# A change to a kernel

A Trainium2 kernel in raw Bass. Each change is traced through the code before it is run; then its result is given, and at the end why.

## The inputs

From the reference program:

~~~python
D_MODEL = 1024
BATCH = 1
SEQ = 256
DEPTH = 2
CHUNK = 64
Q_BLOCK = 128
HEAD_DIM = 64
A_HEADS = 8
A_KV_HEADS = 2
A_WINDOW = 128
A_WINDOW_CHUNKS = A_WINDOW // CHUNK
B_HEADS = 8
FORGET_BIAS_INIT = 2.0
C_HEADS = D_MODEL // (2 * HEAD_DIM)
A_Q = A_HEADS * HEAD_DIM
A_KV = A_KV_HEADS * HEAD_DIM
B_W = B_HEADS * HEAD_DIM
EVEN_IN = A_Q + 2 * A_KV + 3 * B_W + B_HEADS
EVEN_MIX = A_Q + B_W
C_QK = 2 * C_HEADS * HEAD_DIM
C_V = C_HEADS * 2 * HEAD_DIM
ODD_IN = 2 * C_QK + C_V
D_FF = 2816
N_EXPERTS = 8
TOP_K = 2
D_FF_EXPERT = 3584
MOE_BLOCK = 256
N_EVEN = (DEPTH + 1) // 2
N_ODD = DEPTH // 2
ALPHA = (2.0 * DEPTH) ** 0.25
BETA = (8.0 * DEPTH) ** -0.25
LN_EPS = 1e-5
RMS_EPS = 1e-5
NEG_INF = -1e30
kernel_name = "hybrid_swa_fox_diffattn_moe_deepnorm"
_drawn_inputs = setup_inputs
def setup_inputs(seed: int = 0) -> dict:
    key = jax.random.key(seed)
    ks = iter(jax.random.split(key, 32))
    def nrm(shape, scale):
        return scale * jax.random.normal(next(ks), shape, jnp.float32)
    D = D_MODEL
    return {
        "x": nrm((BATCH, SEQ, D), 1.0),
        "e_w_in": nrm((N_EVEN, D, EVEN_IN), D ** -0.5),
        "e_b_forget": FORGET_BIAS_INIT + nrm((N_EVEN, B_HEADS), 0.1),
        "e_sinks": nrm((N_EVEN, A_HEADS), 0.5),
        "e_w_out": nrm((N_EVEN, EVEN_MIX, D), BETA * EVEN_MIX ** -0.5),
        "e_ln1_g": 1.0 + nrm((N_EVEN, D), 0.02),
        "e_ln1_b": nrm((N_EVEN, D), 0.02),
        "e_w_gate": nrm((N_EVEN, D, D_FF), D ** -0.5),
        "e_w_up": nrm((N_EVEN, D, D_FF), D ** -0.5),
        "e_w_down": nrm((N_EVEN, D_FF, D), BETA * D_FF ** -0.5),
        "e_ln2_g": 1.0 + nrm((N_EVEN, D), 0.02),
        "e_ln2_b": nrm((N_EVEN, D), 0.02),
        "o_w_in": nrm((N_ODD, D, ODD_IN), D ** -0.5),
        "o_lambda_q1": nrm((N_ODD, HEAD_DIM), 0.1),
        "o_lambda_k1": nrm((N_ODD, HEAD_DIM), 0.1),
        "o_lambda_q2": nrm((N_ODD, HEAD_DIM), 0.1),
        "o_lambda_k2": nrm((N_ODD, HEAD_DIM), 0.1),
        "o_subln_g": 1.0 + nrm((N_ODD, 2 * HEAD_DIM), 0.02),
        "o_w_out": nrm((N_ODD, C_V, D), BETA * C_V ** -0.5),
        "o_ln1_g": 1.0 + nrm((N_ODD, D), 0.02),
        "o_ln1_b": nrm((N_ODD, D), 0.02),
        "o_w_router": nrm((N_ODD, D, N_EXPERTS), D ** -0.5),
        "o_w_gate": nrm((N_ODD, N_EXPERTS, D, D_FF_EXPERT), D ** -0.5),
        "o_w_up": nrm((N_ODD, N_EXPERTS, D, D_FF_EXPERT), D ** -0.5),
        "o_w_down": nrm((N_ODD, N_EXPERTS, D_FF_EXPERT, D), BETA * D_FF_EXPERT ** -0.5),
        "o_ln2_g": 1.0 + nrm((N_ODD, D), 0.02),
        "o_ln2_b": nrm((N_ODD, D), 0.02),
    }
def setup_inputs(seed=0):
    import zlib
    import numpy as np
    out = dict(_drawn_inputs(seed))
    spreads = {}
    factors = {'e_b_forget': 64.0,
     'e_sinks': 8.0,
     'o_lambda_q1': 3.264,
     'o_lambda_k1': 5.007,
     'o_lambda_q2': 3.233,
     'o_lambda_k2': 4.407,
     'o_subln_g': 7.521,
     'o_ln2_g': 7.793,
     'o_ln2_b': 7.844}
    for name, (base, spread) in spreads.items():
        noise = np.random.default_rng([zlib.crc32(name.encode()), seed]).standard_normal(out[name].shape)
        drawn = base * np.exp(spread * noise) if base else spread * noise
        out[name] = __import__('jax').numpy.asarray(drawn.astype(out[name].dtype))
    for name, factor in factors.items():
        out[name] = (out[name] * factor).astype(out[name].dtype)
    return out
~~~

## The kernel

This version passes the check below. Parts that the changes do not touch are left out, as marked.

~~~python
from contextlib import ExitStack
import numpy as np
import concourse.bass as bass
from concourse import mybir
ALU = mybir.AluOpType
ACT = mybir.ActivationFunctionType
AX_X = mybir.AxisListType.X
F32 = mybir.dt.float32
F32R = mybir.dt.float32r
I32 = mybir.dt.int32
P = 128
D = 1024
TOK = 256
TB = TOK // P
KT = D // P
CHUNK = 64
DH = 64
HEADS = 8
A_Q, A_KV, B_W = 512, 128, 512
D_FF = 2816
N_EXP = 8
D_FFE = 3584
ALPHA = 4.0 ** 0.25
EPS = 1e-5
LAMBDA_INIT = 0.8 - 0.6 * float(np.exp(-0.3))
BIG = 3.0e38
UNIT = 2048
FC = D_FF // 256
EC = D_FFE // 512
U_IN_E, U_OUT, U_FFN, U_IN_O = 10, 4, 3 * FC, 12
K_OUT_E = U_IN_E
K_FFN = K_OUT_E + U_OUT
K_IN_O = K_FFN + U_FFN
K_OUT_O = K_IN_O + U_IN_O
N_DENSE = K_OUT_O + U_OUT
PER_EXP = 6 * EC
SPLIT_AHEAD = 3
N_MOE = N_EXP * PER_EXP
N_PASS0 = N_MOE + SPLIT_AHEAD
DENSE_SLOTS = 7
SLOTS = 14
assert N_DENSE % DENSE_SLOTS == 0 and PER_EXP % SLOTS == 0
assert N_DENSE % SPLIT_AHEAD == 0 and PER_EXP % SPLIT_AHEAD == 0
FFN_ORDER = []
for _c in range(FC):
    FFN_ORDER += [("gate", _c), ("up", _c)] + ([("down", _c - 1)] if _c else [])
FFN_ORDER.append(("down", FC - 1))
EXP_ORDER = []
for _c in range(EC):
    EXP_ORDER += [("gate", _c, 0), ("gate", _c, 1), ("up", _c, 0), ("up", _c, 1)]
    if _c:
        EXP_ORDER += [("down", _c - 1, 0), ("down", _c - 1, 1)]
EXP_ORDER += [("down", EC - 1, 0), ("down", EC - 1, 1)]
C_ID, C_TRI, C_QS, C_IOTA, C_REV, C_END = 0, 128, 384, 388, 516, 524
BIAS_W = 384
B_A, B_B, B_C, B_END = 0, 384, 768, 1152
GROUPS = [("A", 0, 0), ("A", 1, 0), ("B", 0, 0), ("B", 1, 0),
          ("C", 0, 0), ("C", 0, 1), ("C", 1, 0), ("C", 1, 1)]
TR_BEFORE = [0]
for _kind, _qblk, _map in GROUPS:
    TR_BEFORE.append(TR_BEFORE[-1] + (2 * (_qblk + 1) if _kind != "C" or _map == 1 else 0))
WARM_START, WARM_FIRST, WARM_NORM, WARM_HEADS, WARM_TAIL = 9, 26, 16, 8, 14
WARM_ROUTE = (12, 16, 10)
def hidden_after(what, c):
    if what == "up" and c in (0, FC - 1):
        return c
    if what == "down" and c + 1 < FC - 1:
        return c + 1
    return None
def slope(h):
    return 2.0 ** (-(h + 1))
def dense_slot(k):
    if k < N_DENSE:
        return k % DENSE_SLOTS, k // DENSE_SLOTS + 1
    return moe_slot(k - N_DENSE)
def moe_slot(m):
    s = (m + DENSE_SLOTS) % SLOTS
    return s, (N_DENSE // DENSE_SLOTS if s < DENSE_SLOTS else 0) + m // SLOTS + 1
def trunk(nc, x_in, w_dense, w_moe, cst, bias_cst, vec_rows, sinks, b_forget, lam_rows, subln, w_router, out):
    with ExitStack() as ctx:
        def sb(name, shape, dt=F32):
            return ctx.enter_context(nc.sbuf_tensor(name, shape, dt))
        def sem(name):
            return ctx.enter_context(nc.semaphore(name))
# ... lines 85 to 88 left out
        acc = sb("acc", [P, TB, D])
        xth = sb("xth", [P, KT, TOK], F32R)
        xtl = sb("xtl", [P, KT, TOK], F32R)
        hth = sb("hth", [P, 512], F32R)
        htl = sb("htl", [P, 512], F32R)
        htmp = sb("htmp", [P, 512])
        work = sb("work", [P, 1536])
        con = sb("con", [P, C_END])
        wrh = sb("wrh", [P, KT, N_EXP], F32R)
        wrl = sb("wrl", [P, KT, N_EXP], F32R)
        mx = sb("mx", [P, 2, 8])
        negm = sb("negm", [P, 2, 8])
        sm = sb("sm", [P, 4, 8])
        den = sb("den", [P, 2, 8])
        rec = sb("rec", [P, 2, 8])
        snk = sb("snk", [P, 3, 8])
        logf = sb("logf", [P, TB, 8])
        cumtok = sb("cumtok", [P, TB, 8])
        biasb = sb("biasb", [P, 8, BIAS_W])
        stats = sb("stats", [P, TB, 6])
        var = sb("var", [P, 2, 8])
        std = sb("std", [P, 2, 8])
        eps = sb("eps", [P, 1])
        lam = sb("lam", [P, 4])
        posm = sb("posm", [P, TB, 17])
        gates = sb("gates", [P, TB, 17])
        flag = sb("flag", [1, 1], I32)
        lgt = biasb[0:8, 0, 0:TOK]
        extra = raw[:, DENSE_SLOTS * UNIT:]
        qa = extra[:, 0:1024].rearrange("p (b t) -> p b t", t=TOK)
        ka = extra[:, 1024:1536].rearrange("p (b t) -> p b t", t=TOK)
        qb = extra[:, 1536:2560].rearrange("p (b t) -> p b t", t=TOK)
        kb = extra[:, 2560:3584].rearrange("p (b t) -> p b t", t=TOK)
        ve = extra[:, 3584:4864].rearrange("p (t n) -> p t n", t=TB)
        fz = extra[:, 5376:5520].rearrange("p (i n) -> p i n", n=16)
        qo = extra[:, 0:2048].rearrange("p (b t) -> p b t", t=TOK)
        ko = extra[:, 2048:4096].rearrange("p (b t) -> p b t", t=TOK)
        vo = extra[:, 4096:6144].rearrange("p (t n) -> p t n", t=TB)
        S = [extra[:, 6144 + 2048 * i:8192 + 2048 * i].rearrange("p (h n) -> p h n", h=8) for i in range(2)]
        spare = biasb[:, :, :].rearrange("p h n -> p (h n)")
        PT2 = [extra[:, 10240 + 2048 * i:12288 + 2048 * i].rearrange("p (k n) -> p k n", k=2) for i in range(2)]
        PT = 2 * PT2 + [None, PT2[0], None, PT2[1]]
        def hidden(c):
            if c < FC - 1:
                return hth[:, :], htl[:, :]
            return (t[:, 0:2, :].rearrange("p k n -> p (k n)") for t in (xth, xtl))
        gb_extra = extra[:, 12288:14336].rearrange("p (i n) -> p i n", i=2)
        gb_last = raw[:, 0:2048].rearrange("p (i n) -> p i n", i=2)
        bias = work[:, 0:B_END]
        wr_raw = work[:, B_END:B_END + 64].rearrange("p (k n) -> p k n", n=8)
        sub_g = work[:, B_END + 64:B_END + 192]
        lam_in = work[:, B_END + 192:B_END + 384].rearrange("p (i n) -> p i n", n=DH)
        lam_in2 = biasb[:, 0, 0:DH]
        y = work[:, 0:1024]
        ohot = work[:, 1024:1280].rearrange("p (t s) -> p t s", t=TB)
        ohot_t = work[:, 1280:1536]
        rt = [htmp[:, 16 * i:16 * i + 16].rearrange("p (t n) -> p t n", t=TB) for i in range(16)]
        r1 = [htmp[:, 256 + 2 * i:258 + 2 * i] for i in range(8)]
        ident = con[:, C_ID:C_ID + 128]
        tri = con[:, C_TRI:C_TRI + 128]
        ones = con[:, C_TRI + 128:C_TRI + 256]
        iota = con[:, C_IOTA:C_IOTA + 128]
        revidx = con[:, C_REV:C_REV + 8]
        ps = [ctx.enter_context(nc.psum_tensor(f"ps{i}", [P, 512], F32)) for i in range(8)]
        loaded = [sem(f"loaded{i}") for i in range(SLOTS)]
# ... lines 154 to 160 left out
        w_used = sem("w_used")
        src_rdy = sem("src_ready")
        xt_ps = sem("xt_in_psum")
        xth_rdy = sem("xth_ready")
# ... lines 165 to 189 left out
        f_silu = sem("ffn_silu")
        f_h = sem("ffn_hidden")
        f_hi = sem("ffn_hidden_hi")
        f_lo = sem("ffn_hidden_lo")
        wr_h = sem("router_hi")
        wr_l = sem("router_lo")
        lg_ps = sem("logits_in_psum")
        lgt_rdy = sem("logits_t_ready")
        top_v = sem("top2_diff")
        top_s = sem("top2_exp")
        sel_rdy = sem("choice_ready")
        pos_ps = sem("positions_in_psum")
        flag_rdy = sem("flag_ready")
        m_silu = sem("expert_silu")
        m_h = sem("expert_hidden")
        m_tr = sem("expert_hidden_t_in_psum")
        m_hi = sem("expert_hidden_hi")
        m_lo = sem("expert_hidden_lo")
        ga_ps = sem("gathered_in_psum")
        ga_hi = sem("gathered_hi")
        ga_lo = sem("gathered_lo")
        oh_rdy = sem("onehot_ready")
        oht_ps = sem("onehot_t_in_psum")
        oht_rdy = sem("onehot_t_ready")
        ye_rdy = sem("expert_out_ready")
        sc_ps = sem("scattered_in_psum")
        sc_acc = sem("scattered_added")
        dve_self = sem("vector_chain")
        act_self = sem("scalar_chain")
        stored = sem("stored")
        OUT_BANKS = [(0,), (1,), (2,), (3,), None, (0, 1), None, (2, 3)]
        def prob_banks(g):
            return (0, 1) if g == 3 else (6, 7)
        def tile_of(t, i):
            if t == 1:
                return i % 2, i // 2, (2, 3, 0, 1)[i]
            return i // 2, i % 2, i
        BETWEEN = [{4: [("scores", 0, 4)], 5: [("turn", 0, 0), ("scores", 1, 0)],
# ... lines 228 to 232 left out
        def heads_in_psum(qblk):
            return [ps[OUT_BANKS[5 + 2 * qblk][h // 4]][:, (h % 4) * P:(h % 4) * P + P] for h in range(8)]
        VALUE_ORDER = (0, 1, 2, 3, 5, 7)
        SCORE_ORDER = (0, 2, 1, 3, 4, 6, 5, 7)
        def score_at(h):
            return ps[2 * (h % 2) + h // 4], (h // 2 % 2) * 256
        def unit(t, j):
            return t[:, j % SPLIT_AHEAD, :]
        def as_cols(t, j):
            return unit(t, j).rearrange("p (k n) -> p k n", k=KT)
        def as_rows(t, j):
            return unit(t, j).rearrange("p (k n) -> p k n", k=2)
        def as_half(t, j):
            return unit(t, j).rearrange("p (k n) -> p k n", k=4)
        def yb(tb, n):
            return ps[4 + 2 * tb + n]
        block = ctx.enter_context(nc.Block())
        @block.sync
        def _(sp):
            def load(src, s):
                sp.dma_start(raw[:, s * UNIT:(s + 1) * UNIT], src).then_inc(loaded[s], 16)
            for tb in range(TB):
                sp.dma_start(x[:, tb, :], x_in[0, tb * P:(tb + 1) * P, :]).then_inc(x_here[tb], 16)
            for k in range(N_DENSE):
                if k >= DENSE_SLOTS:
                    sp.wait_ge(lo_rdy, k - DENSE_SLOTS + 1)
                load(w_dense[k], dense_slot(k)[0])
            for m in range(SLOTS):
                if m < DENSE_SLOTS - 1:
                    sp.wait_ge(o_ps, 6)
                elif m == DENSE_SLOTS - 1:
                    sp.wait_ge(src_rdy, 8)
                else:
                    sp.wait_ge(lo_rdy, N_DENSE + m - 2 * DENSE_SLOTS + 1)
                load(w_moe[m], moe_slot(m)[0])
            with sp.Fori(0, N_EXP - 1) as e:
                for j in range(PER_EXP):
                    sp.wait_ge(lo_rdy, e * PER_EXP + (N_DENSE + j + 1))
                    load(w_moe[e * PER_EXP + (SLOTS + j)], moe_slot(SLOTS + j)[0])
            for m in range(SLOTS + (N_EXP - 1) * PER_EXP, N_PASS0):
                sp.wait_ge(lo_rdy, N_DENSE + m - SLOTS + 1)
                load(w_moe[m], moe_slot(m)[0])
            sp.wait_ge(flag_rdy, 1)
            more = sp.value_load(flag[0:1, 0:1], min_val=0, max_val=1)
            with sp.If(more > 0):
                with sp.Fori(N_EXP, 2 * N_EXP) as e:
                    for j in range(PER_EXP):
                        m0 = SPLIT_AHEAD + j
                        sp.wait_ge(lo_rdy, e * PER_EXP + (N_DENSE + m0 - SLOTS + 1))
                        load(w_moe[(e - N_EXP) * PER_EXP + m0], moe_slot(m0)[0])
            with sp.Else():
                sp.nop()
            for tb in range(TB):
                sp.wait_ge(src_rdy, 9 + tb)
                sp.dma_start(out[0, tb * P:(tb + 1) * P, :], x[:, tb, :]).then_inc(stored, 16)
            sp.wait_ge(stored, 32)
        @block.gpsimd
        def _(pool):
            pool.dma_start(snk[:, 0, :], sinks.partition_broadcast(P)).then_inc(small_in, 16)
            pool.dma_start(snk[:, 2, :], b_forget.partition_broadcast(P)).then_inc(small_in, 16)
            pool.dma_start(lam_in, lam_rows[0:3].partition_broadcast(P)).then_inc(small_in, 16)
            pool.dma_start(lam_in2, lam_rows[3].partition_broadcast(P)).then_inc(small_in, 16)
            pool.dma_start(sub_g, subln.partition_broadcast(P)).then_inc(small_in, 16)
            pool.wait_ge(loaded[1], 16)
            pool.dma_start(bias, bias_cst).then_inc(tables_in, 16)
            pool.dma_start(wr_raw, w_router).then_inc(tables_in, 16)
            for n, (s, v) in enumerate(((o_ev, 4), (src_rdy, 2), (o_ps, 6))):
                pool.wait_ge(s, v)
                pool.dma_start(gb_extra, vec_rows[n].partition_broadcast(P)).then_inc(gb_in, 16)
            pool.wait_ge(flag_rdy, 1)
            more = pool.value_load(flag[0:1, 0:1], min_val=0, max_val=1)
            with pool.If(more > 0):
                pool.wait_ge(lo_rdy, N_DENSE + N_MOE + N_PASS0)
            with pool.Else():
                pool.wait_ge(lo_rdy, N_DENSE + N_PASS0)
            pool.dma_start(gb_last, vec_rows[3].partition_broadcast(P)).then_inc(gb_in, 16)
        @block.tensor
        def _(pe):
            mm = pe.matmul
            def three(o, lh, ll, rh, rl, start, stop):
                mm(o, lh, rh, start=start, stop=False)
                mm(o, lh, rl, start=False, stop=False)
                return mm(o, ll, rh, start=False, stop=stop)
            def keep_warm(n, bank, tile=ident):
                for _ in range(n):
                    mm(ps[bank][:, 0:P], tile, tile, start=True, stop=True)
            def turn(t, tiles=range(4)):
                src = acc if t in (1, 4) else x
                for j in tiles:
                    if j == 2 and t in (2, 3, 5):
                        keep_warm(WARM_NORM, 3)
                    if j % 2 == 0 and t == 4:
                        keep_warm(WARM_HEADS, 4 - 2 * j)
                    tb, half, bank = tile_of(t, j)
                    if t == 0:
                        pe.wait_ge(x_here[tb], 16)
# ... lines 329 to 331 left out
                    else:
                        pe.wait_ge(src_rdy, 2 * (t - 2) + tb + 1)
                    for i in range(4):
                        kt = 4 * half + i
                        r = pe.transpose(ps[bank][:, i * P:(i + 1) * P], src[:, tb, kt * P:(kt + 1) * P], ident)
                    r.then_inc(xt_ps, 1)
                pe.wait_ge(xth_rdy, 4 * t + tiles[-1] + 1)
                pe.wait_ge(xtl_rdy, 4 * t + tiles[-1] + 1)
            def to_rows(k, bank):
                h, l = as_cols(whi, k), as_cols(wlo, k)
                for b in range(2):
                    for kt in range(KT):
                        c = slice(b * P, b * P + P)
                        r = three(ps[bank][:, b * TOK:(b + 1) * TOK], h[:, kt, c], l[:, kt, c],
                                  xth[:, kt, :], xtl[:, kt, :], kt == 0, kt == KT - 1)
                return r
            def to_cols(k, bank, n, blocks=range(TB)):
                h, l = as_cols(whi, k), as_cols(wlo, k)
                for tb in blocks:
                    for kt in range(KT):
                        t = slice(tb * P, tb * P + P)
                        r = three(ps[bank][:, tb * 256:tb * 256 + n], xth[:, kt, t], xtl[:, kt, t],
                                  h[:, kt, 0:n], l[:, kt, 0:n], kt == 0, kt == KT - 1)
                return r
            def project(k0, kinds):
# ... lines 357 to 376 left out
            def scores(g):
                kind, qblk, mp = GROUPS[g]
                nk = P * (qblk + 1)
                q_cols = slice(qblk * P, qblk * P + P)
# ... lines 381 to 399 left out
            def cumulate():
                pe.wait_ge(fg_v, 4)
                mm(ps[6][:, 0:8], tri, logf[:, 0, :], start=True, stop=True)
                mm(ps[6][:, 8:16], ones, logf[:, 0, :], start=True, stop=False)
                mm(ps[6][:, 8:16], tri, logf[:, 1, :], start=False, stop=True).then_inc(cum_ps, 1)
                for h in range(8):
                    o = ps[h // 2][:, (h % 2) * 256:(h % 2) * 256 + 256]
# ... lines 407 to 449 left out
            def mix(k, tb, first, last, lh, ll):
                h, l = as_rows(whi, k), as_rows(wlo, k)
                for r2 in range(2):
                    for n in range(2):
                        c = slice(n * 512, n * 512 + 512)
                        r = three(yb(tb, n)[:, :], lh(r2, tb), ll(r2, tb), h[:, r2, c], l[:, r2, c],
                                  first and r2 == 0, last and r2 == 1)
                if tb == 1:
                    r.then_inc(w_used, 1)
                elif last:
                    r.then_inc(sum_rdy, 1)
            def out_rows(k0, u, tb):
                pe.wait_ge(lo_rdy, k0 + u + 1)
                mix(k0 + u, tb, u == 0, u == U_OUT - 1,
                    lambda r2, tb: xth[:, 2 * u + r2, tb * P:(tb + 1) * P],
                    lambda r2, tb: xtl[:, 2 * u + r2, tb * P:(tb + 1) * P])
# ... lines 466 to 483 left out
            def odd_end():
                k0 = K_OUT_O
                values(7)
                for tb in range(TB):
                    turn(4, (2 * tb, 2 * tb + 1))
                    for u in range(3):
                        out_rows(k0, u, tb)
                for tb in range(TB):
                    out_rows(k0, 3, tb)
            def down(c, tb, k):
                h, l = hidden(c)
                mix(k, tb, c == 0, c == FC - 1,
                    lambda r2, tb: h[:, r2 * TOK + tb * P:r2 * TOK + (tb + 1) * P],
                    lambda r2, tb: l[:, r2 * TOK + tb * P:r2 * TOK + (tb + 1) * P])
            pe.wait_ge(zeroed, 1)
            keep_warm(WARM_START, 5, htmp[:, 0:P])
            turn(0)
            keep_warm(WARM_FIRST, 5)
            project(0, [256] + 7 * [None] + [256, 256])
            even_end()
            turn(2)
# ... lines 505 to 524 left out
            turn(3)
            project(K_IN_O, 8 * [None] + 4 * [256])
            odd_end()
            turn(5)
            pe.wait_ge(wr_l, 1)
            for kt in range(KT):
                for i, (a, b) in enumerate(((wrh, xth), (wrh, xtl), (wrl, xth), (wrl, xtl))):
                    r = mm(ps[0][0:8, 0:TOK], a[:, kt, :], b[:, kt, :],
                           start=kt == 0 and i == 0, stop=kt == KT - 1 and i == 3)
            r.then_inc(lg_ps, 1)
            pe.wait_ge(lgt_rdy, 1)
            for tb in range(TB):
                r = pe.transpose(ps[2][:, tb * 8:tb * 8 + 8], lgt[:, tb * P:(tb + 1) * P], ident[0:8, 0:8])
            r.then_inc(lg_ps, 1)
            keep_warm(WARM_ROUTE[0], 5)
            pe.wait_ge(sel_rdy, 1)
            chosen = rt[10]
            mm(ps[1][:, 0:8], tri, chosen[:, 0, :], start=True, stop=True)
            mm(ps[1][:, 8:16], ones, chosen[:, 0, :], start=True, stop=False)
            mm(ps[1][:, 8:16], tri, chosen[:, 1, :], start=False, stop=True)
            mm(ps[1][0:1, 16:24], ones[:, 0:1], chosen[:, 0, :], start=True, stop=False)
            mm(ps[1][0:1, 16:24], ones[:, 0:1], chosen[:, 1, :], start=False, stop=True).then_inc(pos_ps, 1)
            keep_warm(WARM_ROUTE[1], 5)
            def gather(n):
                pe.wait_ge(oh_rdy, n + 1)
                for kt in range(KT):
                    bank = ps[1 if kt < 4 else 3]
                    for tb in range(TB):
                        r = mm(bank[:, (kt % 4) * P:(kt % 4) * P + P], x[:, tb, kt * P:(kt + 1) * P],
                               ohot[:, tb, :], start=tb == 0, stop=tb == TB - 1)
                r.then_inc(ga_ps, 1)
            def scatter(n, tb):
                if tb == 0:
                    pe.wait_ge(ye_rdy, n + 1)
                    pe.wait_ge(oht_rdy, n + 1)
                for nn in range(2):
                    i = 2 * tb + nn
                    if tb == 1:
                        pe.wait_ge(sc_acc, n * 4 + (i - 1))
                    mm(ps[7 if i % 2 == 0 else 4][:, :], ohot_t[:, tb * P:(tb + 1) * P],
                       y[:, nn * 512:(nn + 1) * 512], start=True, stop=True).then_inc(sc_ps, 1)
            def expert(e):
                def hidden_t(c):
                    pe.wait_ge(m_h, e * EC + (c + 1))
                    if c == 0:
                        pe.wait_ge(sc_acc, e * 4 + 4)
                    for i in range(4):
                        r = pe.transpose(ps[4][:, i * P:(i + 1) * P], htmp[:, i * P:(i + 1) * P], ident)
                    r.then_inc(m_tr, 1)
                for j, (what, c, half) in enumerate(EXP_ORDER):
# ... lines 575 to 587 left out
                                          c == EC - 1 and half == 1 and r2 == 1)
                    else:
                        bank = ps[(0 if what == "gate" else 2) + c % 2]
                        h, l = as_half(whi, j), as_half(wlo, j)
                        for i in range(4):
                            kt = 4 * half + i
                            r = three(bank[:, :], xth[:, kt, 0:P], xtl[:, kt, 0:P], h[:, i, :], l[:, i, :],
                                      kt == 0, kt == KT - 1)
                    r.then_inc(w_used, 1)
                    if j == 1:
                        scatter(e, 0)
                    if j == 3:
                        scatter(e, 1)
                    if j == 5:
                        pe.wait_ge(sc_acc, e * 4 + 3)
                        for tb in range(TB):
                            r = pe.transpose(ps[7][:, tb * P:(tb + 1) * P], ohot[:, tb, :], ident)
                        r.then_inc(oht_ps, 1)
                    if (what, half) == ("gate", 1) and c:
                        hidden_t(c - 1)
                    if j == PER_EXP - 3:
                        hidden_t(EC - 1)
                        gather(e + 1)
            gather(0)
            keep_warm(WARM_ROUTE[2], 5)
            with pe.Fori(0, N_EXP) as e:
                expert(e)
            keep_warm(WARM_TAIL, 0)
            pe.wait_ge(flag_rdy, 1)
            more = pe.value_load(flag[0:1, 0:1], min_val=0, max_val=1)
            with pe.If(more > 0):
                with pe.Fori(N_EXP, 2 * N_EXP) as e:
                    expert(e)
                scatter(2 * N_EXP, 0)
                scatter(2 * N_EXP, 1)
            with pe.Else():
                scatter(N_EXP, 0)
                scatter(N_EXP, 1)
        @block.scalar
        def _(act):
            A = act.activation
            def hi(wait, used, j, slot):
                act.wait_ge(loaded[slot], wait)
                if used is not None:
                    act.wait_ge(w_used, used)
                A(unit(whi, j), raw[:, slot * UNIT:(slot + 1) * UNIT], ACT.Copy).then_inc(hi_rdy, 1)
            def split(k):
                s, n = dense_slot(k)
                hi(16 * n, k - SPLIT_AHEAD + 1 if k >= SPLIT_AHEAD else None, k, s)
            def splits(k):
                if k + 2 not in (K_FFN, K_IN_O, N_DENSE):
                    split(k + SPLIT_AHEAD)
            def turned(t, tiles=range(4)):
                for i in tiles:
                    tb, half, bank = tile_of(t, i)
                    act.wait_ge(xt_ps, 4 * t + i + 1)
                    A(xth[:, 4 * half:4 * half + 4, tb * P:(tb + 1) * P],
                      ps[bank][:, :].rearrange("p (k n) -> p k n", k=4), ACT.Copy).then_inc(xth_rdy, 1)
            chained = [0]
            def link(r):
                chained[0] += 1
                r.then_inc(act_self, 1)
                act.wait_ge(act_self, chained[0])
            def root(i, v, n):
                A(std[:, i, 0:v.shape[1]], v, ACT.Sqrt, bias=eps[:, 0:1], scale=1.0 / n).then_inc(std_rdy, 1)
            def norm_mean(n, tb):
                st = stats[:, tb, :]
                for h in range(2):
                    act.wait_ge(added, 4 * n + 2 * tb + h + 1)
                    r = A(spare[:, h * 512:(h + 1) * 512], acc[:, tb, h * 512:(h + 1) * 512], ACT.Copy,
                          accum_out=st[:, h:h + 1])
                link(r)
                link(A(st[:, 2:3], st[:, 1:2], ACT.Copy, scale=-1.0 / D))
                A(st[:, 3:4], st[:, 0:1], ACT.Identity, bias=st[:, 2:3], scale=-1.0 / D).then_inc(mean_rdy, 1)
            def norm_root(n, tb):
                st = stats[:, tb, :]
                act.wait_ge(mean_rdy, 2 * n + tb + 1)
                link(A(spare[:, 1024:2048], acc[:, tb, :], ACT.Square, bias=st[:, 3:4], accum_out=st[:, 4:5]))
                root(tb, st[:, 4:5], D)
            def norm(k, n, t):
                A(stats[:, 0, 5:6], eps[:, 0:1], ACT.Sqrt)
                norm_mean(n, 0)
                norm_root(n, 0)
                norm_mean(n, 1)
                norm_root(n, 1)
                turned(t)
                split(k - 1 + SPLIT_AHEAD)
            def exps(g):
                act.wait_ge(neg_rdy, g + 1)
                nk = P * (GROUPS[g][1] + 1)
                for h in range(8):
                    A(S[g % 2][:, h, 0:nk], S[g % 2][:, h, 0:nk], ACT.Exp, bias=negm[:, g % 2, h:h + 1],
                      accum_out=sm[:, g % 4, h:h + 1]).then_inc(e_rdy, 1)
                if GROUPS[g][0] == "A":
                    A(den[:, g % 2, :], den[:, g % 2, :], ACT.Exp).then_inc(snk_exp, 1)
            def probs_out(g):
                n = TR_BEFORE[g]
                if g >= 2:
                    act.wait_ge(o_ps, min(g - 1, 4))
                for kt in range(GROUPS[g][1] + 1):
                    for half in range(2):
                        act.wait_ge(tr_ps, n + 1)
                        A(PT[g][:, kt, half * 512:(half + 1) * 512], ps[prob_banks(g)[half]][:, :],
                          ACT.Copy).then_inc(pt_ev, 1)
                        n += 1
            def between(layer, i):
                for what, g, _ in BETWEEN[layer].get(i, ()):
                    if what == "scores":
                        exps(g)
                    if what == "turn":
                        probs_out(g)
            def even_end():
                turned(1, (0, 1))
                exps(3)
                split(U_IN_E - 1 + SPLIT_AHEAD)
                probs_out(3)
                turned(1, (2, 3))
# ... lines 705 to 723 left out
            def evac_odd(i):
# ... lines 725 to 736 left out
                r.then_inc(in_ev, 1)
            act.dma_start(con[:, :], cst).then_inc(c_in, 16)
            act.wait_ge(c_in, 16)
            A(lam[:, 0:1], con[:, 0:1], ACT.Copy)
# ... lines 741 to 799 left out
            A(y, iota.unsqueeze(1).to_broadcast([P, 8, P]), ACT.Copy, scale=0.0).then_inc(ye_rdy, 1)
            A(ohot_t, con[:, 0:256], ACT.Copy, scale=0.0).then_inc(oht_rdy, 1)
            def gathered(n):
                for q in range(2):
                    act.wait_ge(ga_ps, n + 1)
                    r = A(xth[:, 4 * q:4 * q + 4, 0:P], ps[1 + 2 * q][:, :].rearrange("p (k n) -> p k n", k=4), ACT.Copy)
                r.then_inc(ga_hi, 1)
            def expert(e):
                for j, (what, c, half) in enumerate(EXP_ORDER):
# ... lines 809 to 811 left out
                    if j == 6:
                        act.wait_ge(oht_ps, e + 1)
                        A(ohot_t, ps[7][:, 0:256], ACT.Copy).then_inc(oht_rdy, 1)
                    if (what, half) == ("up", 1):
                        act.wait_ge(w_used, e * PER_EXP + (N_DENSE + j + 1))
# ... lines 817 to 843 left out
        def _(dve):
            chained = [0]
            def link(r):
                chained[0] += 1
                r.then_inc(dve_self, 1)
                dve.wait_ge(dve_self, chained[0])
            def lo(count, j, slot):
                dve.wait_ge(hi_rdy, count)
                dve.tensor_tensor(unit(wlo, j), raw[:, slot * UNIT:(slot + 1) * UNIT],
                                  unit(whi, j).bitcast(F32), ALU.subtract).then_inc(lo_rdy, 1)
            def split(k):
                lo(k + 1, k, dense_slot(k)[0])
            def splits(k):
                if k + 2 not in (K_FFN, K_IN_O, N_DENSE):
                    split(k + SPLIT_AHEAD)
            def turned(t, tiles=range(4)):
                for i in tiles:
                    tb, half, bank = tile_of(t, i)
                    part = (slice(None), slice(4 * half, 4 * half + 4), slice(tb * P, (tb + 1) * P))
                    dve.wait_ge(xth_rdy, 4 * t + i + 1)
                    dve.tensor_tensor(xtl[part], ps[bank][:, :].rearrange("p (k n) -> p k n", k=4),
                                      xth[part].bitcast(F32), ALU.subtract).then_inc(xtl_rdy, 1)
            def score_max(g):
# ... lines 867 to 886 left out
                else:
                    dve.tensor_scalar(negm[:, g % 2, :], mx[:, g % 2, :], -1.0, None, ALU.mult).then_inc(neg_rdy, 1)
            def head_out(g):
                kind, qblk, _ = GROUPS[g]
# ... lines 891 to 914 left out
            def head_norm(qblk):
                dve.wait_ge(sq_rdy, qblk + 1)
                dve.tensor_tensor(var[:, qblk, :], var[:, qblk, :], den[:, qblk, :], ALU.mult).then_inc(var_rdy, 1)
            def head_norm_end(qblk):
                dve.wait_ge(std_rdy, 5 + qblk)
                link(dve.reciprocal(std[:, qblk, :], std[:, qblk, :]))
                link(dve.tensor_tensor(std[:, qblk, :], std[:, qblk, :], rec[:, qblk, :], ALU.mult))
                for h, o in enumerate(heads_in_psum(qblk)):
                    r = dve.scalar_tensor_tensor(out=acc[:, qblk, h * P:(h + 1) * P], in0=o,
                                                 scalar=std[:, qblk, h:h + 1], in1=sub_g,
                                                 op0=ALU.mult, op1=ALU.mult)
                r.then_inc(src_rdy, 1)
            def between(layer, i):
                for what, g, _ in BETWEEN[layer].get(i, ()):
                    if what == "scores":
                        score_max(g)
                    if what == "values" and layer == 0:
                        head_out(g)
            def even_end():
                score_max(3)
                turned(1, (0, 1))
                head_out(2)
                split(U_IN_E - 1 + SPLIT_AHEAD)
                head_out(3)
                turned(1, (2, 3))
            def odd_end():
                head_norm(0)
                head_norm_end(0)
                turned(4, (0, 1))
                split(K_OUT_O - 1 + SPLIT_AHEAD)
                head_norm(1)
                head_norm_end(1)
                turned(4, (2, 3))
            def norm_sum(k, n, tb):
                if tb == 0:
                    dve.wait_ge(sum_rdy, n + 1)
                else:
                    dve.wait_ge(w_used, k + 1)
                for h in range(2):
                    c = slice(h * 512, h * 512 + 512)
                    dve.scalar_tensor_tensor(out=acc[:, tb, c], in0=x[:, tb, c], scalar=ALPHA,
                                             in1=yb(tb, h)[:, :], op0=ALU.mult, op1=ALU.add).then_inc(added, 1)
            def norm_end(n, tb, roots, gb):
                if tb == 0:
                    dve.wait_ge(gb_in, 16 * (n + 1))
                dve.wait_ge(mean_rdy, 2 * n + tb + 1)
                link(dve.scalar_tensor_tensor(out=x[:, tb, :], in0=acc[:, tb, :], scalar=stats[:, tb, 3:4],
                                              in1=gb[:, 0, :], op0=ALU.add, op1=ALU.mult))
                dve.wait_ge(std_rdy, roots + tb + 1)
                link(dve.reciprocal(std[:, tb, 0:1], std[:, tb, 0:1]))
                dve.scalar_tensor_tensor(out=x[:, tb, :], in0=x[:, tb, :], scalar=std[:, tb, 0:1],
                                         in1=gb[:, 1, :], op0=ALU.mult, op1=ALU.add).then_inc(src_rdy, 1)
            def norm(k, n, roots, t):
                norm_sum(k, n, 0)
                norm_end(n, 0, roots, gb_extra)
                norm_sum(k, n, 1)
                norm_end(n, 1, roots, gb_extra)
                turned(t)
                split(k - 1 + SPLIT_AHEAD)
# ... lines 974 to 980 left out
            for k in range(N_DENSE):
# ... lines 982 to 1003 left out
                if k == 1:
# ... lines 1005 to 1020 left out
                    dve.wait_ge(fg_s, 1)
                    dve.tensor_scalar(fz[:, 3, :], fz[:, 2, :], 1.0, None, ALU.add).then_inc(fg_v, 1)
                    dve.wait_ge(fg_v, 2)
                    link(dve.tensor_scalar(fz[:, 5, :], fz[:, 3, :], -1.0, None, ALU.add))
# ... lines 1025 to 1028 left out
                    link(dve.tensor_tensor(fz[:, 7, :], fz[:, 4, :], fz[:, 5, :], ALU.add))
                    dve.tensor_scalar(fz[:, 8, :], fz[:, 1, :], 0.0, None, ALU.min).then_inc(fg_v, 1)
                    dve.wait_ge(fg_v, 3)
                    dve.tensor_tensor(logf[:, :, :], fz[:, 8, :].rearrange("p (t n) -> p t n", t=TB),
# ... lines 1033 to 1059 left out
            def over(a):
                return a.unsqueeze(2).to_broadcast([P, TB, 8])
            def pick_top(src, m, k1, oh):
                link(dve.tensor_reduce(m, src, AX_X, ALU.max))
                link(dve.tensor_tensor(eq, src, over(m), ALU.is_equal))
                link(dve.tensor_tensor(cand, eq, rev_b, ALU.mult))
                link(dve.tensor_reduce(k1, cand, AX_X, ALU.max))
                link(dve.tensor_tensor(oh, cand, over(k1), ALU.is_equal))
            dve.wait_ge(lg_ps, 1)
            dve.tensor_copy(lgt[:, :], ps[0][0:8, 0:TOK]).then_inc(lgt_rdy, 1)
            dve.wait_ge(lg_ps, 2)
            link(dve.tensor_copy(lg, ps[2][:, 0:16].rearrange("p (t n) -> p t n", t=TB)))
# ... lines 1072 to 1078 left out
            dve.wait_ge(top_s, 1)
            link(dve.tensor_scalar(r1[6], r1[3], 1.0, None, ALU.add))
            link(dve.reciprocal(r1[6], r1[6]))
            link(dve.tensor_tensor(r1[7], r1[3], r1[6], ALU.mult))
# ... lines 1083 to 1087 left out
            link(dve.tensor_tensor(pos, ps[1][:, 0:16].rearrange("p (t n) -> p t n", t=TB), chosen, ALU.mult))
            link(dve.tensor_scalar(posm[:, :, 0:8], pos, -1.0, None, ALU.add))
            link(dve.tensor_scalar(posm[:, :, 8:16], pos, -1.0 - P, None, ALU.add))
            link(dve.tensor_reduce(r1[4][0:1, 0:1], ps[1][0:1, 16:24], AX_X, ALU.max))
            link(dve.tensor_scalar(r1[4][0:1, 0:1], r1[4][0:1, 0:1], float(P), None, ALU.is_gt))
            dve.tensor_copy(flag[:, :], r1[4][0:1, 0:1]).then_inc(flag_rdy, 1)
            link(dve.tensor_scalar(acc[:, :, :], x[:, :, :], ALPHA, None, ALU.mult))
            def one_hot(n, e):
                for tb in range(TB):
                    r = dve.tensor_scalar(ohot[:, tb, :], iota, posm[:, tb, bass.ds(e, 1)], None, ALU.is_equal)
                r.then_inc(oh_rdy, 1)
            def gathered(n):
                dve.wait_ge(ga_hi, n + 1)
                for q in range(2):
                    part = (slice(None), slice(4 * q, 4 * q + 4), slice(0, P))
                    r = dve.tensor_tensor(xtl[part], ps[1 + 2 * q][:, :].rearrange("p (k n) -> p k n", k=4),
                                          xth[part].bitcast(F32), ALU.subtract)
                r.then_inc(ga_lo, 1)
            def scattered(n, tb):
                for nn in range(2):
                    i = 2 * tb + nn
                    o = acc[:, tb, nn * 512:(nn + 1) * 512]
                    dve.wait_ge(sc_ps, n * 4 + (i + 1))
                    dve.scalar_tensor_tensor(out=o, in0=ps[7 if i % 2 == 0 else 4][:, :],
                                             scalar=gates[:, tb, bass.ds(n, 1)], in1=o,
                                             op0=ALU.mult, op1=ALU.add).then_inc(sc_acc, 1)
            def expert(e):
                for j, (what, c, half) in enumerate(EXP_ORDER):
                    if j != PER_EXP - 3:
                        lo(e * PER_EXP + (N_DENSE + j + SPLIT_AHEAD + 1), j, moe_slot(j + SPLIT_AHEAD)[0])
                    if (what, half) == ("up", 1):
                        dve.wait_ge(m_silu, e * EC + (c + 1))
                        dve.tensor_tensor(htmp[:, :], htmp[:, :], ps[2 + c % 2][:, :], ALU.mult).then_inc(m_h, 1)
                    if j == 1:
                        scattered(e, 0)
                    if j == 3:
                        scattered(e, 1)
                    if j == 6:
                        dve.wait_ge(oht_ps, e + 1)
                        one_hot(e + 1, e + 1)
                    if ((what, half) == ("gate", 1) and c) or j == PER_EXP - 3:
                        dve.wait_ge(m_hi, e * EC + (c if j != PER_EXP - 3 else EC))
                        dve.tensor_tensor(htl[:, :], ps[4][:, :], hth[:, :].bitcast(F32), ALU.subtract).then_inc(m_lo, 1)
                    if j == PER_EXP - 3:
                        lo(e * PER_EXP + (N_DENSE + j + SPLIT_AHEAD + 1), j, moe_slot(j + SPLIT_AHEAD)[0])
                        gathered(e + 1)
            one_hot(0, 0)
            gathered(0)
            with dve.Fori(0, N_EXP) as e:
                expert(e)
            dve.wait_ge(flag_rdy, 1)
            more = dve.value_load(flag[0:1, 0:1], min_val=0, max_val=1)
            with dve.If(more > 0):
                with dve.Fori(N_EXP, 2 * N_EXP) as e:
                    expert(e)
                scattered(2 * N_EXP, 0)
                scattered(2 * N_EXP, 1)
                dve.wait_ge(sc_acc, 4 * (2 * N_EXP + 1))
            with dve.Else():
                scattered(N_EXP, 0)
                scattered(N_EXP, 1)
                dve.wait_ge(sc_acc, 4 * (N_EXP + 1))
            dve.memset(stats[:, 0, 5:6], 0.0).then_inc(added, 4)
            for tb in range(TB):
                norm_end(3, tb, 8, gb_last)
def constants():
    c = np.zeros((P, C_END), np.float32)
    c[:, C_ID:C_ID + P] = np.eye(P)
    c[:, C_TRI:C_TRI + P] = np.triu(np.ones((P, P)))
    c[:, C_TRI + P:C_TRI + 2 * P] = 1.0
    for b in range(4):
        for r in range(2):
            c[64 * r:64 * r + 64, C_QS + b] = DH ** -0.5 / slope(2 * b + r)
    c[:, C_IOTA:C_IOTA + P] = np.arange(P)
    c[:, C_REV:C_REV + 8] = np.arange(8, 0, -1)
    t, s = np.arange(TOK)[:, None], np.arange(TOK)[None, :]
    near = -np.abs(t - s).astype(np.float32)
    ok = {B_A: (s // CHUNK <= t // CHUNK) & (s // CHUNK >= t // CHUNK - 1), B_B: s <= t, B_C: s // CHUNK <= t // CHUNK}
    b = np.zeros((P, B_END), np.float32)
    for at, valid in ok.items():
        full = np.where(valid, 0.0 if at == B_B else near, -1e30 if at == B_B else -1e34)
        b[:, at:at + P] = full[0:P, 0:P]
        b[:, at + P:at + BIAS_W] = full[P:TOK, :]
    return c, b
def col_units(w):
    n = w.shape[1] // 256
    return w.reshape(KT, P, n, 256).transpose(2, 1, 0, 3).reshape(n, P, UNIT)
def row_units(w):
    n = w.shape[0] // 256
    return w.reshape(n, 2, P, D).transpose(0, 2, 1, 3).reshape(n, P, UNIT)
def dense_stream(e_w_in, e_w_out, e_w_gate, e_w_up, e_w_down, o_w_in, o_w_out):
    w = e_w_in
    k0 = A_Q
    b0 = A_Q + 2 * A_KV
    ka = w[:, k0:k0 + A_KV]
    cols = [w[:, k0 + A_KV:b0], w[:, b0 + 3 * B_W:], np.zeros((D, 120), w.dtype),
            w[:, 0:A_Q], ka, ka[:, DH:], ka[:, :DH],
            w[:, b0:b0 + 3 * B_W]]
    gate, up, down = col_units(e_w_gate), col_units(e_w_up), row_units(e_w_down)
    part = {"gate": gate, "up": up, "down": down}
    ffn = np.stack([part[what][c] for what, c in FFN_ORDER])
    return np.concatenate([col_units(np.concatenate(cols, axis=1)), row_units(e_w_out), ffn,
                           col_units(o_w_in)[[0, 1, 4, 5, 2, 3, 6, 7, 8, 9, 10, 11]], row_units(o_w_out)])
def expert_stream(w_gate, w_up, w_down):
    out = np.empty((N_MOE + SPLIT_AHEAD, P, UNIT), w_gate.dtype)
    for e in range(N_EXP):
        for j, (what, c, half) in enumerate(EXP_ORDER):
            if what == "down":
                r = c * 512 + half * 256
                u = w_down[e, r:r + 256].reshape(2, P, D)
            else:
                w = w_gate if what == "gate" else w_up
                u = w[e, half * 512:half * 512 + 512, c * 512:(c + 1) * 512].reshape(4, P, 512)
            out[e * PER_EXP + j] = u.transpose(1, 0, 2).reshape(P, UNIT)
    out[N_MOE:] = out[:SPLIT_AHEAD]
    return out
def kernel(**inputs):
    import concourse.bacc as bacc
    from concourse.bass_utils import run_bass_kernel_spmd
    a = {k: np.asarray(v) for k, v in inputs.items()}
    cst, bias_cst = constants()
    arrays = {
# ... lines 1210 to 1214 left out
        "bias_cst": bias_cst,
        "vec_rows": np.stack([np.stack([a[f"{l}_ln{n}_g"][0], a[f"{l}_ln{n}_b"][0]])
                              for l in "eo" for n in (1, 2)]),
        "sinks": a["e_sinks"][0],
        "b_forget": a["e_b_forget"][0],
        "lam_rows": np.stack([a["o_lambda_q1"][0], a["o_lambda_k1"][0], a["o_lambda_q2"][0], a["o_lambda_k2"][0]]),
        "subln": a["o_subln_g"][0],
        "w_router": a["o_w_router"][0].reshape(KT, P, N_EXP).transpose(1, 0, 2),
    }
    nc = bacc.Bacc("TRN2", target_bir_lowering=False, num_devices=1, dynamic_dma_scratch_size=4096)
    arrays = {k: np.ascontiguousarray(v) for k, v in arrays.items()}
    args = [nc.dram_tensor(k, v.shape, mybir.dt.from_np(v.dtype), kind="ExternalInput").ap()
            for k, v in arrays.items()]
    out = nc.dram_tensor("out", (1, TOK, D), F32, kind="ExternalOutput").ap()
# ... lines 1229 to 1232 left out
~~~

## The check

Each version is built for the chip and then run in the instruction-level simulator with its race detector on. The run must end, and the outputs must be finite and agree with the reference within bounds. A version can fail by a data race, a semaphore race, a deadlock, NaN or inf, wrong values, a read of memory that it has not written, or a refusal by the build. The simulator fills memory that was never written with NaN and refuses most reads of bytes that still belong to an earlier tile. The race detector takes semaphore waits and drains, with what follows from them, as order. Queue order serves between TensorE's matmuls and transposes, except in the row-tile case below; on another engine it does not order a compute instruction's write after an earlier compute instruction's read, whatever the distance. It also counts as data races, when nothing orders them, two engines on one PSUM bank and 32-partition quadrant, reads included; two matmuls from different row tiles of one tiling mode into one bank and quadrant; and two Pool instructions in which different Q7 cores both read or both write the same 16 partitions, the cores being counted from each operand's start partition. A wait on an engine's compute instruction covers its earlier compute instructions. Most reads of SBUF or PSUM bytes last written under another tensor's name are refused, padding included.

## Change 1, to the kernel above

~~~diff
--- before.py
+++ after.py
@@ -51,7 +51,7 @@
     if _c:
         EXP_ORDER += [("down", _c - 1, 0), ("down", _c - 1, 1)]
 EXP_ORDER += [("down", EC - 1, 0), ("down", EC - 1, 1)]
-C_ID, C_TRI, C_QS, C_IOTA, C_REV, C_END = 0, 128, 384, 388, 516, 524
+C_ID, C_TRI, C_QS, C_IOTA, C_REV, C_TOK, C_END = 0, 128, 384, 388, 516, 524, 526
 BIAS_W = 384
 B_A, B_B, B_C, B_END = 0, 384, 768, 1152
 GROUPS = [("A", 0, 0), ("A", 1, 0), ("B", 0, 0), ("B", 1, 0),
@@ -113,6 +113,8 @@
         posm = sb("posm", [P, TB, 17])
         gates = sb("gates", [P, TB, 17])
         flag = sb("flag", [1, 1], I32)
+        slot_tok = sb("slot_tok", [P, 1], I32)
+        x_rows = nc.dram_tensor("x_rows", (TOK, D), F32, kind="Internal").ap()
         lgt = biasb[0:8, 0, 0:TOK]
         extra = raw[:, DENSE_SLOTS * UNIT:]
         qa = extra[:, 0:1024].rearrange("p (b t) -> p b t", t=TOK)
@@ -126,6 +128,7 @@
         vo = extra[:, 4096:6144].rearrange("p (t n) -> p t n", t=TB)
         S = [extra[:, 6144 + 2048 * i:8192 + 2048 * i].rearrange("p (h n) -> p h n", h=8) for i in range(2)]
         spare = biasb[:, :, :].rearrange("p h n -> p (h n)")
+        xg = spare[:, 2048:3072]
         PT2 = [extra[:, 10240 + 2048 * i:12288 + 2048 * i].rearrange("p (k n) -> p k n", k=2) for i in range(2)]
         PT = 2 * PT2 + [None, PT2[0], None, PT2[1]]
         def hidden(c):
@@ -205,6 +208,10 @@
         m_tr = sem("expert_hidden_t_in_psum")
         m_hi = sem("expert_hidden_hi")
         m_lo = sem("expert_hidden_lo")
+        xr_out = sem("x_rows_written")
+        ix_ps = sem("slot_tokens_in_psum")
+        ix_rdy = sem("slot_tokens_ready")
+        ga_in = sem("gathered_rows_in")
         ga_ps = sem("gathered_in_psum")
         ga_hi = sem("gathered_hi")
         ga_lo = sem("gathered_lo")
@@ -261,7 +268,9 @@
                 if m < DENSE_SLOTS - 1:
                     sp.wait_ge(o_ps, 6)
                 elif m == DENSE_SLOTS - 1:
-                    sp.wait_ge(src_rdy, 8)
+                    for tb in range(TB):
+                        sp.wait_ge(src_rdy, 7 + tb)
+                        sp.dma_start(x_rows[tb * P:(tb + 1) * P, :], x[:, tb, :]).then_inc(xr_out, 16)
                 else:
                     sp.wait_ge(lo_rdy, N_DENSE + m - 2 * DENSE_SLOTS + 1)
                 load(w_moe[m], moe_slot(m)[0])
@@ -299,9 +308,20 @@
             for n, (s, v) in enumerate(((o_ev, 4), (src_rdy, 2), (o_ps, 6))):
                 pool.wait_ge(s, v)
                 pool.dma_start(gb_extra, vec_rows[n].partition_broadcast(P)).then_inc(gb_in, 16)
+            def gather_rows(n):
+                pool.wait_ge(ix_rdy, n)
+                pool.wait_ge(ga_ps, n)
+                pool.indirect_dma_start(out=xg, out_offset=None, in_=x_rows[:, :],
+                                        in_offset=bass.IndirectOffsetOnAxis(ap=slot_tok[:, 0:1], axis=0),
+                                        bounds_check=TOK - 1, oob_is_err=False).then_inc(ga_in, 16)
+            pool.wait_ge(xr_out, 32)
+            with pool.Fori(0, N_EXP) as e:
+                gather_rows(e + 1)
             pool.wait_ge(flag_rdy, 1)
             more = pool.value_load(flag[0:1, 0:1], min_val=0, max_val=1)
             with pool.If(more > 0):
+                with pool.Fori(N_EXP, 2 * N_EXP) as e:
+                    gather_rows(e + 1)
                 pool.wait_ge(lo_rdy, N_DENSE + N_MOE + N_PASS0)
             with pool.Else():
                 pool.wait_ge(lo_rdy, N_DENSE + N_PASS0)
@@ -553,6 +573,18 @@
                         r = mm(bank[:, (kt % 4) * P:(kt % 4) * P + P], x[:, tb, kt * P:(kt + 1) * P],
                                ohot[:, tb, :], start=tb == 0, stop=tb == TB - 1)
                 r.then_inc(ga_ps, 1)
+            def find_rows(n):
+                pe.wait_ge(oh_rdy, n + 1)
+                for tb in range(TB):
+                    r = mm(ps[7][:, 256:257], ohot[:, tb, :], con[:, C_TOK + tb:C_TOK + tb + 1],
+                           start=tb == 0, stop=tb == TB - 1)
+                r.then_inc(ix_ps, 1)
+            def turn_rows(n):
+                pe.wait_ge(ga_in, n * 16)
+                for kt in range(KT):
+                    bank = ps[1 if kt < 4 else 3]
+                    r = pe.transpose(bank[:, (kt % 4) * P:(kt % 4) * P + P], xg[:, kt * P:(kt + 1) * P], ident)
+                r.then_inc(ga_ps, 1)
             def scatter(n, tb):
                 if tb == 0:
                     pe.wait_ge(ye_rdy, n + 1)
@@ -603,11 +635,13 @@
                         for tb in range(TB):
                             r = pe.transpose(ps[7][:, tb * P:(tb + 1) * P], ohot[:, tb, :], ident)
                         r.then_inc(oht_ps, 1)
+                    if j == 8:
+                        find_rows(e + 1)
                     if (what, half) == ("gate", 1) and c:
                         hidden_t(c - 1)
                     if j == PER_EXP - 3:
                         hidden_t(EC - 1)
-                        gather(e + 1)
+                        turn_rows(e + 1)
             gather(0)
             keep_warm(WARM_ROUTE[2], 5)
             with pe.Fori(0, N_EXP) as e:
@@ -1125,6 +1159,9 @@
                     if j == 6:
                         dve.wait_ge(oht_ps, e + 1)
                         one_hot(e + 1, e + 1)
+                    if j == 9:
+                        dve.wait_ge(ix_ps, e + 1)
+                        dve.tensor_copy(slot_tok[:, :], ps[7][:, 256:257]).then_inc(ix_rdy, 1)
                     if ((what, half) == ("gate", 1) and c) or j == PER_EXP - 3:
                         dve.wait_ge(m_hi, e * EC + (c if j != PER_EXP - 3 else EC))
                         dve.tensor_tensor(htl[:, :], ps[4][:, :], hth[:, :].bitcast(F32), ALU.subtract).then_inc(m_lo, 1)
@@ -1160,6 +1197,7 @@
             c[64 * r:64 * r + 64, C_QS + b] = DH ** -0.5 / slope(2 * b + r)
     c[:, C_IOTA:C_IOTA + P] = np.arange(P)
     c[:, C_REV:C_REV + 8] = np.arange(8, 0, -1)
+    c[:, C_TOK:C_TOK + TB] = np.arange(TOK).reshape(TB, P).T
     t, s = np.arange(TOK)[:, None], np.arange(TOK)[None, :]
     near = -np.abs(t - s).astype(np.float32)
     ok = {B_A: (s // CHUNK <= t // CHUNK) & (s // CHUNK >= t // CHUNK - 1), B_B: s <= t, B_C: s // CHUNK <= t // CHUNK}
~~~

### Trace

1. The diff, hunk by hunk.
 - Constants: `C_TOK` = 524, `C_END` goes from 524 to 526; `con` grows by 8 bytes per partition.
 - Buffers: `slot_tok` [P,1] int32 and an internal DRAM tensor `x_rows` [256,1024].
 - `xg = spare[:, 2048:3072]`, a view of `biasb`.
 - Semaphores: `xr_out`, `ix_ps`, `ix_rdy`, `ga_in`.
 - SP: the wait `src_rdy, 8` becomes waits for 7 and 8, each followed by a store of half of `x` to `x_rows`.
 - Pool: `gather_rows(n)`, an indirect load into `xg`, in loops over the experts.
 - TensorE: `find_rows` (`ps[7]` column 256) and `turn_rows` (banks 1 and 3).
 - TensorE loop: `find_rows(e + 1)` at j = 8; `gather(e + 1)` becomes `turn_rows(e + 1)`.
 - VectorE: at j = 9 it copies `ps[7][:, 256:257]` to `slot_tok`.
 - `constants()` fills the two token columns.

2. Space. In bytes per partition after the change, taking lines 85 to 88 as `raw`, `x`, `whi`, `wlo` at the sizes their uses imply: 114688 + 8192 + 49152; `acc` 8192; `xth`/`xtl` 16384; `hth`/`htl`/`htmp` 6144; `work` 6144; `con` 2104; `wrh`/`wrl` 512; `biasb` 12288. That is 223800. The small tensors before the change add 1080 and `slot_tok` 4, giving 224884. Rounding every tensor up to 32 bytes gives about 225056. Against 229376 less the 4096 of `dynamic_dma_scratch_size`, or 225280, it fits narrowly. Those tensors' declarations are unseen.

3. Are the constants right? `np.arange(TOK).reshape(TB, P).T` is [128,2]; column tb holds tb*128 + p. `find_rows` sums ohot[:, tb, slot] times that column, so slot s gets its token number, 0 to 255, exact in fp32. An empty slot gets 0, a valid row. Its hidden values are finite, and its one-hot row is zero, so the scatter adds nothing. Indices stay within `TOK - 1`.

4. SP and `x_rows`. `turn(5)` waits `2 * (t - 2) + tb + 1` = 7 and 8, so the two blocks of `x` are final at those counts. The loop still passes 8 before `load(w_moe[6], ...)`. Pool waits `xr_out` 32 before any indirect read; only two stores increment it, so 32 means both landed, which agrees with the Trainium skill's DMA page on full completion counts.
 Could the final `norm_end(3, ...)` overwrite `x` under the store? Pool's wait precedes `ga_in`, TensorE waits `ga_in`, and VectorE later waits on TensorE increments. Ordered.

5. Pool's counts. For e = 0, `gather_rows(1)` waits `ix_rdy` 1 and `ga_ps` 1; `gather(0)` gives the latter. For e = 3, `ga_ps` 4 means `turn_rows(3)` has read `xg`. For e = 7 both waits are 8: `ix_rdy` reaches 8 in expert 7, and `ga_ps` 8 came from `turn_rows(7)` in expert 6. TensorE then waits `ga_in` 128. No cycle: Pool needs the VectorE copy at j = 9, while TensorE blocks only at j = PER_EXP - 3 = 39. With `more`, the loop runs on to 16 with the same arithmetic.

6. `xg` bytes. `biasb` holds 8*384 = 3072 columns, so 2048:3072 fits. `norm_mean` and `norm_root` use 0:2048, and `lgt` uses 0:256. The DMA writes all 1024 columns on 128 partitions before the transposes read, under the name `biasb`. Earlier attention use is long past through `ix_rdy`.
 `slot_tok` is rewritten at j = 9 of the next expert. That follows `oht_ps` from a TensorE stream that already waited on `ga_in`, so the DMA's index read is over.

7. `turn_rows` writes banks 1 and 3 at the place where `gather` did, after `hidden_t(EC - 1)`, whose `m_h` wait covers VectorE's last `up` read. The dropped `oh_rdy` wait now sits in `find_rows`, earlier on the same queue. `ga_ps` still rises once per expert.

8. `find_rows` in bank 7. The order is gate0 at j = 0, 1; up0 at 2, 3; gate1 at 4, 5; up1 at 6, 7; down0 at 8, 9; gate2 at 10, 11. At j = 5 TensorE waits `sc_acc, e * 4 + 3` and transposes into `ps[7]` columns 0 to 255, raising `oht_ps`. Two engines follow:
 - ScalarE, at j = 6: `A(ohot_t, ps[7][:, 0:256], ACT.Copy).then_inc(oht_rdy, 1)`.
 - VectorE, at j = 6: waits `oht_ps`, then runs `one_hot(e + 1, e + 1)`, raising `oh_rdy`.
 At j = 8 TensorE waits `oh_rdy, n + 1` (2 for e = 0) and writes `ps[7][:, 256:257]`, all four quadrants. The columns are disjoint, but the Trainium skill's PSUM page makes bank and quadrant the unit of collision, so the ScalarE read must be ordered before this write.

9. Does `oh_rdy` carry that order? VectorE's `one_hot` waits `oht_ps`, a TensorE event, not `oht_rdy`. VectorE's iteration 6 first runs `lo` with count `N_DENSE + 10`, for unit 9. Both engines run three units ahead, so the ScalarE split for unit 9 belongs to its iteration 6. Lines 809 to 811, ahead of `if j == 6`, are left out; a split there would come before the copy and cover nothing after it. The VectorE mirror places its split first in the iteration.

10. Does another TensorE wait before that write carry it? A weight wait for unit 8 covers ScalarE's split of iteration 5. Unit 10, split in iteration 7 behind the copy, is needed only at j = 10. `hidden_t(0)` at j = 5 waits `m_h`, from VectorE j = 3. The low hidden half for c = 0 is made by VectorE at j = 5, so a `m_lo` wait at j = 8 reaches only that far. `hidden_t(1)` comes at j = 11. The only printed TensorE wait on `oht_rdy` is in `scatter`, at j = 1 with value e + 1: the previous expert's copy. Lines 575 to 587 are partly unseen; no printed line supplies the order.

11. Does the reverse order hold, with the copy always after the write? The copy waits only `oht_ps, e + 1`, raised at j = 5. So neither direction is ordered, in every expert from e = 0. A TensorE write and a ScalarE read on one bank and quadrant then form a bank conflict for the detector, even though two weight units would normally give the copy time.

12. The VectorE read at j = 9 waits `ix_ps`; its `lo` for unit 12 follows ScalarE's iteration 9, so VectorE and ScalarE do not meet in bank 7. The next `scatter` write follows later VectorE increments that TensorE waits for. The start flag at j = 8 clears bits of bank 7 only, where no sum is open.

13. Weighing. Indices, counts, space and the DRAM round trip close. What remains is bank 7: ScalarE's read of the transposed one-hot against the new matmul at j = 8, joined by no printed wait. It is met in expert 0. The doubt is in the omitted ScalarE and TensorE lines. The forecast is a data race reported as a PSUM bank conflict.

Verdict before the run: it fails with a data race (chance of passing: 14 in 100).

### Result

The version failed with a data race.

~~~text
PsumBankConflict: PSUM bank conflict (core 0): PE WRITE(ps7) and the earlier Activation READ(ps7) both use PSUM bank 7, partitions 0-31, and nothing orders them: the earlier instruction is Activation instruction #305 and engine PE is only synchronized with Activation instructions through #304.
Prior Instruction I-6693 : ACT Activation wait:S[onehot_t_in_psum]>=R[Activation_tmp_6690] out=[dt.float32@work_set+1280:[[1536, 128], [1, 256]]] in=[dt.float32@ps7_set:[[512, 128], [1, 256]], 0, 1, 0] func=ActivationFunctionType.Copy  update:S[onehot_t_ready]++1
Current Instruction I-4700 :  PE Matmult wait:S[onehot_ready]>=R[PE_tmp_4697] out=[dt.float32@ps7_set+256:[[512, 128], [1, 1]]] in=[dt.float32@con_set+524:[[526, 128], [1, 1]], dt.float32@work_set+1024:[[1536, 128], [1, 128]]] start_tensor_calc=True stop_tensor_calc=False tile_size=(128, 128) tile_position=(0, 0) 
~~~

## Trying a fix

Steps 8 to 11 found it: Activation #305 is the `ohot_t` copy reading `ps7` columns 0 to 255, while `find_rows` writes column 256 after waiting only on `onehot_ready`. `oht_rdy` starts at 1 and each copy adds one, so expert e needs e + 2, which is n + 1.

~~~diff
--- before.py
+++ after.py
@@ -576,4 +576,5 @@
             def find_rows(n):
                 pe.wait_ge(oh_rdy, n + 1)
+                pe.wait_ge(oht_rdy, n + 1)
                 for tb in range(TB):
                     r = mm(ps[7][:, 256:257], ohot[:, tb, :], con[:, C_TOK + tb:C_TOK + tb + 1],
~~~

For n = e + 1 the new wait asks for e + 2, reached exactly when this expert's ScalarE copy completes, so `find_rows` follows that read. The copy depends on `oht_ps` from j = 5 and on units already used, so no cycle is expected. VectorE's read at j = 9 then also follows the copy through `ix_ps`. No space is added. The remaining risk is a fault the first one hid, in the indirect DMA or a left-out line. Chance of passing: 85 in 100.

The patched version passed the check.

The run confirms that the added wait closes the reported race and that the rest of the change passes on the checked inputs, the first `pool.Fori` loop included; it was not run on a chip. The patch cures the fault with one order, between ScalarE's copy and `find_rows`. It gives up only the overlap of the copy with that matmul and with what TensorE issues after it. No part of the change is taken back, and the printed lines show no other place to mend.

## Why change 1 failed

The rule that decides the case is on the Trainium skill's PSUM page: two engines on one bank and 32-partition quadrant need an order between them, whether or not their columns are disjoint.

In the kernel before the change the next printed TensorE write to bank 7 after the copy was `scatter`, behind its own `pe.wait_ge(oht_rdy, n + 1)`.

A chip has the hazard too: the PSUM page measures such overlaps raising `PSUM_COLLISION`, with wrong data mostly read. Whether these two would overlap in time was not run.

The trace in hindsight. The forecast was right. Steps 8 to 10 decided it: bank 7 as the unit, `oh_rdy` as VectorE's signal, and no printed `oht_rdy` wait between the copy and the write.

The recounts hold: `oh_rdy` 2 for e = 0, unit 9 split in iteration 6, `ga_in` 128, 224884 and 225056 bytes.

Step 9 rested on left-out lines 809 to 811 and step 10 on 575 to 587; the failing run shows that neither supplied the order. Step 2 assumed unseen declarations and a 4096-byte deduction; the build ran, so space was no obstacle. The patched version keeps the constants, the gather counts, the DRAM round trip and step 5's `Fori` loops, so those doubts close for the simulator, as far as the checked inputs reach. Whether they took the `more` branch is not shown.

To carry over. When a change adds a TensorE write to a PSUM bank and quadrant that another engine still reads, look for an order between the read and the write, such as a wait on an increment that the reader makes on the read itself or on a later compute instruction or drain, taken directly or through an engine that has itself waited on one, or an order that puts the write first. A wait on a third engine that was only released by the same event does not cover the read, even at disjoint columns.
